# A change to a kernel

A Trainium2 kernel in raw Bass. Each change is traced through the code before it is run; then its result is given, and at the end why.

## The inputs

From the reference program:

~~~python
D_MODEL = 1024
BATCH = 1
SEQ = 256
DEPTH = 2
MLSTM_HEADS = 4
MLSTM_QK_DIM = 128
MLSTM_V_DIM = 256
MLSTM_CHUNK = 64
CONV_K = 4
SB_HEADS = 16
SB_HEAD_DIM = D_MODEL // SB_HEADS
Q_BLOCK = 128
N_EXPERTS = 64
TOP_K = 8
N_GROUPS = 8
TOPK_GROUPS = 4
EXPERT_FF = 128
SHARED_FF = 256
ROUTED_SCALE = 2.5
EPS = 1e-6
MLSTM_QK = MLSTM_HEADS * MLSTM_QK_DIM
MLSTM_V = MLSTM_HEADS * MLSTM_V_DIM
SB_WIDTH = SB_HEADS * SB_HEAD_DIM
IN_WIDTH = 2 * MLSTM_QK + 2 * MLSTM_V + 2 * MLSTM_HEADS + 3 * SB_WIDTH + 2 * D_MODEL
kernel_name = 'hybrid_mlstm_stickbreak_moe'
_drawn_inputs = setup_inputs
def setup_inputs(seed: int = 0) -> dict:
    key = jax.random.key(seed)
    ks = jax.random.split(key, 24)
    nrm = lambda k, shape, sc: jax.random.normal(k, shape, jnp.float32) * sc
    E, F, FS = N_EXPERTS, EXPERT_FF, SHARED_FF
    return {
        'x': nrm(ks[0], (BATCH, SEQ, D_MODEL), 1.0),
        'c': nrm(ks[1], (BATCH, D_MODEL), 1.0),
        'ada_w': nrm(ks[2], (DEPTH, D_MODEL, 6 * D_MODEL), 0.5 * D_MODEL ** -0.5),
        'ada_b': nrm(ks[3], (DEPTH, 6 * D_MODEL), 0.02),
        'norm1_w': 1.0 + nrm(ks[4], (DEPTH, D_MODEL), 0.05),
        'w_in': nrm(ks[5], (DEPTH, D_MODEL, IN_WIDTH), D_MODEL ** -0.5),
        'conv_w': nrm(ks[6], (DEPTH, CONV_K, 2 * MLSTM_QK), CONV_K ** -0.5),
        'conv_b': nrm(ks[7], (DEPTH, 2 * MLSTM_QK), 0.02),
        'm_igate_b': nrm(ks[8], (DEPTH, MLSTM_HEADS), 0.1),
        'm_fgate_b': 3.0 + nrm(ks[9], (DEPTH, MLSTM_HEADS), 0.5),
        'm_norm_w': 1.0 + nrm(ks[10], (DEPTH, MLSTM_V), 0.05),
        'w_proj_a': nrm(ks[11], (DEPTH, MLSTM_V, D_MODEL), MLSTM_V ** -0.5),
        'w_proj_b': nrm(ks[12], (DEPTH, SB_WIDTH, D_MODEL), SB_WIDTH ** -0.5),
        'w_out': nrm(ks[13], (DEPTH, D_MODEL, D_MODEL), D_MODEL ** -0.5),
        'norm2_w': 1.0 + nrm(ks[14], (DEPTH, D_MODEL), 0.05),
        'router_w': nrm(ks[15], (DEPTH, D_MODEL, E), D_MODEL ** -0.5),
        'router_b': nrm(ks[16], (DEPTH, E), 0.01),
        'w_gate': nrm(ks[17], (DEPTH, E, D_MODEL, F), D_MODEL ** -0.5),
        'w_up': nrm(ks[18], (DEPTH, E, D_MODEL, F), D_MODEL ** -0.5),
        'w_down': nrm(ks[19], (DEPTH, E, F, D_MODEL), F ** -0.5),
        'sh_gate': nrm(ks[20], (DEPTH, D_MODEL, FS), D_MODEL ** -0.5),
        'sh_up': nrm(ks[21], (DEPTH, D_MODEL, FS), D_MODEL ** -0.5),
        'sh_down': nrm(ks[22], (DEPTH, FS, D_MODEL), FS ** -0.5),
        'final_norm_w': 1.0 + nrm(ks[23], (D_MODEL,), 0.05),
    }
def setup_inputs(seed=0):
    import zlib
    import numpy as np
    out = dict(_drawn_inputs(seed))
    spreads = {}
    factors = {'conv_b': 4.56, 'm_igate_b': 64.0}
    for name, (base, spread) in spreads.items():
        noise = np.random.default_rng([zlib.crc32(name.encode()), seed]).standard_normal(out[name].shape)
        drawn = base * np.exp(spread * noise) if base else spread * noise
        out[name] = __import__('jax').numpy.asarray(drawn.astype(out[name].dtype))
    for name, factor in factors.items():
        out[name] = (out[name] * factor).astype(out[name].dtype)
    return out
~~~

## The kernel

This version passes the check below. Parts that the changes do not touch are left out, as marked.

~~~python
from contextlib import ExitStack
import concourse.bass as bass
from concourse import mybir
F32 = mybir.dt.float32
F32R = mybir.dt.float32r
ALU = mybir.AluOpType
ACT = mybir.ActivationFunctionType
AX = mybir.AxisListType
P = 128
EPS = 1e-6
ROUTED_SCALE = 2.5
TOP_K, TOPK_GROUPS, N_GROUPS = 8, 4, 8
RING = 4
AHEAD = RING - 1
MASKED = -1e30
FAR = 3e38
# ... lines 17 to 23 stand in the diff
def hold(eng, sem):
    eng.sem_inc(sem, 1)
class Steps:
    def __init__(self, eng, sem, per_layer):
        self.eng, self.sem, self.per_layer = eng, sem, per_layer
# ... lines 29 to 36 left out
    def link(self, ins):
        self.count(ins)
        self.wait_for(self.k)
def trunk(nc, x, c, ada_w, ada_b, norm1_w, w_in, conv_w, conv_b, m_igate_b, m_fgate_b, m_norm_w,
          w_proj_a, w_proj_b, w_out, norm2_w, router_w, router_b, w_gate, w_up, w_down,
          sh_gate, sh_up, sh_down, final_norm_w, gates_dram, out):
    _, T, D = x.shape
    L = ada_w.shape[0]
    TB, KB = T // P, D // P
    E, FF = w_gate.shape[1], w_gate.shape[3]
    H = m_igate_b.shape[1]
    QK = conv_w.shape[2] // (2 * H)
    V = w_proj_a.shape[1] // H
    DH = 64
    NPAIR = D // (2 * DH)
# ... lines 52 to 55 left out
    EG = E // N_GROUPS
    CAUSAL = T + P
    PAIRS_IT, SB_U = 4, 16
    SBQ = [1, 4, 8, 12]
    ML_U = 8
    PJ_U = 4
# ... lines 62 to 65 left out
    g_out = g_pj + KB // 2 * PJ_U // RING
    g_moe = g_out + 3
    g_post = g_moe + E * 3 // RING
    GL = g_post + 1
    NVAL = NPAIR // 2 + H
    with ExitStack() as ctx:
        def sb(name, shape, dt=F32):
            return ctx.enter_context(nc.sbuf_tensor(name, shape, dt))
        def sem(name):
            return ctx.enter_context(nc.semaphore(name))
        PS = ctx.enter_context(nc.psum_tensor("PS", [P, 8, 512], F32))
# ... lines 77 to 81 left out
        x_sb = sb("x_sb", [P, TB, D])
        h_hi = sb("h_hi", [P, KB, T], F32R)
        h_lo = sb("h_lo", [P, KB, T], F32R)
        hm_hi = sb("hm_hi", [P, KB, T], F32R)
        hm_lo = sb("hm_lo", [P, KB, T], F32R)
        hs_hi = sb("hs_hi", [P, KB, T], F32R)
# ... lines 88 to 94 stand in the diff
        h_full = gb_sb[:, 0:4, :].rearrange("p (a b) t -> p a (b t)", a=2)
        zt = sb("zt", [P, 2, CAUSAL])
        sp = sb("sp", [P, 2, CAUSAL])
        sp_hi = sb("sp_hi", [P, 2, CAUSAL], F32R)
        sp_lo = sb("sp_lo", [P, 2, CAUSAL], F32R)
# ... lines 100 to 105 stand in the diff
        v_hi = sb("v_hi", [P, TB, VA], F32R)
        v_lo = sb("v_lo", [P, TB, VA], F32R)
        sv_hi = sb("sv_hi", [P, TB, 2 * P], F32R)
        sv_lo = sb("sv_lo", [P, TB, 2 * P], F32R)
        qk_pad = sb("qk_pad", [P, 2, NT - 1 + T])
        conv = sb("conv", [P, 2, T])
        sig = sb("sig", [P, 2, T])
        mo_sb = sb("mo_sb", [P, 2, T])
# ... lines 114 to 116 left out
        ident = sb("ident", [P, P])
        ident_r = sb("ident_r", [P, P], F32R)
        ones = sb("ones", [P, P])
        negmask = sb("negmask", [P, P], F32R)
        negtri = sb("negtri", [P, P], F32R)
        negones = sb("negones", [P, P], F32R)
# ... lines 123 to 126 left out
        NROW = NT * KB + 2 * KB
        par_rows = sb("par_rows", [NROW, P])
        par = sb("par", [P, NROW])
# ... lines 130 to 135 left out
        st = sb("st", [P, 8, 2])
        rb = sb("rb", [P, E])
        sc = sb("sc", [P, TB, E])
        sel = sb("sel", [P, TB, E])
        rep = sb("rep", [P, TB, E])
        gts = sb("gts", [P, TB, E])
        m8 = sb("m8", [P, TB, N_GROUPS, 8])
        gp = sb("gp", [P, TB, 16])
# ... lines 144 to 150 stand in the diff
        r_i, r_f, r_b, r_m, r_t, r_e = rows
        w_s0, w_s1 = M_sb, att[:].rearrange("p a b -> p (a b)")[:, 0:H * P].rearrange("p (h t) -> p h t", h=H)
        S_f, S_hi, S_lo = sp[:, 0, :], sp_hi[:, 0, :], sp_lo[:, 0, :]
# ... lines 154 to 170 left out
        adan_used = sem("adan_used")
# ... lines 172 to 178 stand in the diff
        h_ready = sem("h_ready")
# ... lines 180 to 189 left out
        g_ready = sem("g_ready")
        qkhi_ready = sem("qkhi_ready")
        qk_ready = sem("qk_ready")
        vhi_ready = sem("vhi_ready")
        v_ready = sem("v_ready")
        z_done = sem("z_done")
        ln_ready = sem("ln_ready")
# ... lines 197 to 200 left out
        att_ready = sem("att_ready")
# ... lines 202 to 226 left out
        sg_ready = sem("sg_ready")
# ... lines 228 to 235 stand in the diff
        gT_stored = sem("gT_stored")
# ... lines 237 to 244 left out
        pool_held, pe_held, dve_held = sem("pool_held"), sem("pe_held"), sem("dve_held")
# ... lines 246 to 253 stand in the diff
            def load(src, g, i, width=1024):
                sp_e.wait_ge(lo_ready, g * RING + i + 1)
                sp_e.dma_start(raw[:, i % RING, 0:width].rearrange("p (k n) -> p k n", n=src.shape[-1]),
# ... lines 257 to 327 left out
        def _(pool):
# ... lines 329 to 385 left out
            with pool.Fori(0, L) as l:
# ... lines 387 to 401 left out
                load_small(g1_sb[:], ada_b[ds(l), 2 * D:3 * D].to_broadcast([P, D]))
                load_small(rb[:], router_b[ds(l), :].to_broadcast([P, E]))
                assert len(small) == N_SMALL
                pool.wait_ge(mix_added, l * 8 + 4)
                hold(pool, pool_held)
                pool.dma_start(g2_sb[:], ada_b[ds(l), 5 * D:6 * D].to_broadcast([P, D])).then_inc(g2_loaded, 16)
                conditioning(l, 1)
                pool.wait_ge(w_ready, l * (2 * H) + 2 * H)
                hold(pool, pool_held)
# ... lines 411 to 414 left out
                pool.wait_ge(gT_ready, l * 1 + 1)
                hold(pool, pool_held)
                pool.dma_start(gates_dram, gT).then_inc(gT_stored, 16)
# ... lines 418 to 452 left out
        def _(act):
            act.wait_ge(c_loaded, 16)
            nc.scalar.activation(c_sb[:, 1, :], c_sb[:, 0, :], ACT.Sigmoid).then_inc(sig_ready, 1)
            def split(g, i, width=1024):
                act.wait_ge(unit_used, g * RING + i + 1)
                act.wait_ge(raw_loaded[i % RING], (g + i // RING + 1) * 16)
                nc.scalar.activation(w_hi[:, i % RING, 0:width], raw[:, i % RING, 0:width], ACT.Copy
# ... lines 460 to 483 stand in the diff
                act.wait_ge(row_v, l * 3 + 3)
                nc.scalar.activation(r_t, r_t, ACT.Exp, scale=-1.0).then_inc(row_a, 1)
# ... lines 486 to 488 left out
                nc.scalar.activation(r_e, r_e, ACT.Exp, scale=-1.0).then_inc(row_a, 1)
                with act.Fori(0, NPAIR // PAIRS_IT) as it:
                    gi = g + g_sb + it * (SB_U // RING)
# ... lines 492 to 499 stand in the diff
                        act.wait_ge(av_done, n + 1)
                        for a in range(2):
                            q = slice(a * DH, (a + 1) * DH)
                            nc.scalar.activation(hs_hi[q, ds(jj), :],
                                                 PS[q, 3:4, a * T:(a + 1) * T], ACT.Copy).then_inc(hshi_ready, 1)
                    def ga_part(i, jj, bank=2):
                        split(gi, i + AHEAD)
                        used(gi, i)
                        nc.scalar.activation(ga_sb[:, ds(jj), :], PS[:, bank:bank + 1, 0:T], ACT.Copy).then_inc(g_evac, 1)
                    for j in range(PAIRS_IT):
                        n, u = pr + j, SBQ[j]
                        split(gi, u + AHEAD)
                        split(gi, u + 1 + AHEAD)
                        used(gi, u + 1)
                        nc.scalar.activation(qk_hi[:, 0, :], PS[:, 0, 0:T], ACT.Copy, scale=DH ** -0.5
                                             ).then_inc(qkhi_ready, 1)
                        nc.scalar.activation(qk_hi[:, 1, :], PS[:, 0, T:2 * T], ACT.Copy).then_inc(qkhi_ready, 1)
                        if j:
                            par2 = (j - 1) % 2
                            att_part(n - 1)
                        split(gi, u + 2 + AHEAD)
                        if j % 2:
                            used(gi, u + 2)
# ... lines 523 to 529 stand in the diff
                        act.wait_ge(ln_ready, n * 3 + 2)
                        nc.scalar.activation(zt[:], zt[:], ACT.Ln, bias=1.0).then_inc(ln_ready, 1)
# ... lines 532 to 534 left out
                    par2 = (PAIRS_IT - 1) % 2
# ... lines 536 to 543 left out
                for h in range(H):
                    nc.scalar.activation(w_s1[:, h, :], M_sb[:, h, P:T], ACT.Exp, bias=ucol[:, 1, h:h + 1],
                                         scale=-1.0).then_inc(w_ready, 1)
# ... lines 547 to 550 left out
                with act.Fori(0, H) as it:
# ... lines 552 to 576 left out
                    for t in range(TB):
                        nc.scalar.activation(hmn[:, t, :], PS[:, 4 + t, 0:V], ACT.Square, scale=st[:, 2, t:t + 1],
                                             accum_out=st[:, 3, t:t + 1]).then_inc(sq_ready, 1)
# ... lines 580 to 585 left out
                with act.Fori(0, KB // 2) as it:
                    gi = g + g_pj + it * (PJ_U // RING)
                    for b in range(2):
# ... lines 589 to 591 left out
                        nc.scalar.activation(sig[:, 0, :], ga_sb[:, ds(it * 2 + b), :].rearrange("p a t -> p (a t)"),
                                             ACT.Sigmoid).then_inc(sg_ready, 1)
                        nc.scalar.activation(sig[:, 1, :], gb_sb[:, ds(it * 2 + b), :].rearrange("p a t -> p (a t)"),
                                             ACT.Sigmoid).then_inc(sg_ready, 1)
                        split(gi, 2 * b + 2 + AHEAD)
                        act.wait_ge(yf_ready, n + 3)
                        nc.scalar.activation(h_hi[:, ds(it * 2 + b), :], y1.rearrange("p (a t) -> p a t", a=1),
# ... lines 599 to 609 stand in the diff
                    used(gi, i)
                    nc.scalar.activation(sig[:, par, :], PS[:, 6 + par, 0:T], ACT.Silu).then_inc(silu_ready, 1)
                    act.wait_ge(hid_full, n + 4)
                    nc.scalar.activation(hid_hi[:, par, :], conv[:, par, :], ACT.Copy).then_inc(hidhi_ready, 1)
                split(g + g_out, 11 + AHEAD)
                hidden(l * EV, 1, g + g_out, 11)
                with act.Fori(0, E // EXP_IT) as it:
                    gi = g + g_moe + it * 3
                    for e in range(EXP_IT):
                        split(gi, 3 * e + AHEAD)
                        split(gi, 3 * e + 1 + AHEAD)
                        hidden(l * EV + it * EXP_IT + (e + 1), e % 2, gi, 3 * e + 1)
# ... lines 622 to 629 stand in the diff
            link = steps.link
# ... lines 631 to 633 left out
            dve.sem_inc(yf_ready, 2)
# ... lines 635 to 640 stand in the diff
            v.tensor_tensor(cond[:], c_sb[:, 0, :], c_sb[:, 1, :], ALU.mult).then_inc(row_v, 1)
# ... lines 642 to 650 left out
            def split(g, i, width=1024):
                dve.wait_ge(hi_ready, g * RING + i + 1)
                s = i % RING
                v.tensor_tensor(w_lo[:, s, 0:width], raw[:, s, 0:width], w_hi[:, s, 0:width].bitcast(F32),
                                ALU.subtract).then_inc(lo_ready, 1)
            def used(g, i):
                dve.wait_ge(unit_used, g * RING + (i + 1 + RING))
            def rsqrt(a, y, t):
                link(v.tensor_scalar(y.bitcast(mybir.dt.int32), a.bitcast(mybir.dt.int32), -0.5, 1597463007.0,
                                     ALU.mult, ALU.add))
                for i in range(3):
                    link(v.scalar_tensor_tensor(t, y, -0.5, y, ALU.mult, ALU.mult))
# ... lines 663 to 676 stand in the diff
                        dve.wait_ge(h_ready, n * 4 + (b - 1))
# ... lines 678 to 697 left out
            with dve.Fori(0, L) as l:
# ... lines 699 to 728 left out
                with dve.Fori(0, NPAIR // PAIRS_IT) as it:
# ... lines 730 to 741 left out
                    for j in range(PAIRS_IT):
                        n, u = pr + j, SBQ[j]
                        split(gi, u + AHEAD)
                        split(gi, u + 1 + AHEAD)
                        dve.wait_ge(qkhi_ready, l * (2 * NPAIR + H) + (it * (2 * PAIRS_IT) + 2 * j) + 2)
                        v.scalar_tensor_tensor(qk_lo[:, 0, :], PS[:, 0, 0:T], DH ** -0.5, qk_hi[:, 0, :].bitcast(F32),
                                               ALU.mult, ALU.subtract)
                        v.tensor_tensor(qk_lo[:, 1, :], PS[:, 0, T:2 * T], qk_hi[:, 1, :].bitcast(F32),
                                        ALU.subtract).then_inc(qk_ready, 1)
                        if j:
                            att_part(n - 1)
                        split(gi, u + 2 + AHEAD)
                        if j % 2:
                            dve.wait_ge(vhi_ready, l * NVAL + it * (PAIRS_IT // 2) + (j // 2 + 1))
                            v.tensor_tensor(sv_lo[:].rearrange("p a b -> p (a b)"), PS[:, 1, :],
# ... lines 757 to 763 stand in the diff
                        dve.wait_ge(sphi_ready, n + 1)
                        v.tensor_tensor(sp_lo[:], sp[:], sp_hi[:].bitcast(F32), ALU.subtract).then_inc(splo_ready, 1)
# ... lines 766 to 783 left out
                with dve.Fori(0, H) as it:
# ... lines 785 to 808 left out
                    dve.wait_ge(sig_ready, n + 2)
                    link(v.scalar_tensor_tensor(conv[:, 0, :], conv[:, 0, :], QK ** -0.5, sig[:, 0, :],
                                                ALU.mult, ALU.mult))
                    v.tensor_tensor(conv[:, 1, :], conv[:, 1, :], sig[:, 1, :], ALU.mult).then_inc(qkf_ready, 1)
                    dve.wait_ge(qkhi_ready, l * (2 * NPAIR + H) + it + (2 * NPAIR + 1))
                    v.tensor_tensor(qk_lo[:], conv[:], qk_hi[:].bitcast(F32), ALU.subtract).then_inc(qk_ready, 1)
                    dve.wait_ge(vhi_ready, l * NVAL + it + (NPAIR // 2 + 1))
                    v.tensor_tensor(v_lo[:, :, 0:V], PS[:, 1, :].rearrange("p (a v) -> p a v", v=V),
                                    v_hi[:, :, 0:V].bitcast(F32), ALU.subtract).then_inc(v_ready, 1)
# ... lines 818 to 863 left out
                with dve.Fori(0, KB // 2) as it:
                    gi = g + g_pj + it * (PJ_U // RING)
                    steps.at(l * ND + n_ada + it * 4)
                    for b in range(2):
# ... lines 868 to 875 left out
                        v.tensor_tensor(y1, y1, y2, ALU.add).then_inc(yf_ready, 1)
                        dve.wait_ge(yhi_ready, n + 1)
                        v.tensor_tensor(h_lo[:, ds(it * 2 + b), :], y1.rearrange("p (a t) -> p a t", a=1),
                                        h_hi[:, ds(it * 2 + b), :].bitcast(F32), ALU.subtract).then_inc(y_ready, 1)
                n_pj = n_ada + KB // 2 * 4
                steps.at(l * ND + n_pj)
# ... lines 882 to 903 stand in the diff
                    for q in range(N_GROUPS):
                        ins = v.max(m8[:, t, q, :], sel[:, t, q * EG:(q + 1) * EG])
# ... lines 906 to 917 left out
# ... lines 918 to 929 stand in the diff
                link(ins)
                hold(dve, dve_held)
# ... lines 932 to 942 left out
                def hidden(n, par, gate):
                    dve.wait_ge(silu_ready, n + 1)
                    ins = v.tensor_tensor(conv[:, par, :], sig[:, par, :], PS[:, 6 + par, T:2 * T], ALU.mult)
                    if gate is not None:
                        link(ins)
                        ins = v.tensor_tensor(conv[:, par, :], conv[:, par, :], gate_b[:, gate, :], ALU.mult)
                    ins.then_inc(hid_full, 1)
# ... lines 950 to 959 stand in the diff
                    steps.at(l * ND + n_moe + it * EXP_IT)
                    for e in range(EXP_IT):
                        split(gi, 3 * e + AHEAD)
                        split(gi, 3 * e + 1 + AHEAD)
                        if e % 2 == 0:
                            dve.wait_ge(gate_loaded[e // 2], (l * (E // EXP_IT) + it + 1) * 16)
                        hidden(l * EV + it * EXP_IT + (e + 1), e % 2, e)
                        split(gi, 3 * e + 2 + AHEAD)
                n_post = n_moe + E
# ... lines 969 to 977 stand in the diff
                                              h_full[:, h, :], ALU.add)
                        ins.then_inc(mix_added, 1)
                        dve.wait_ge(mix_added, l * 8 + (9 + 2 * t + h))
# ... lines 981 to 990 left out
        def _(pe):
            mm = nc.tensor.matmul
            pe.sem_inc(unit_used, RING)
            pe.wait_ge(consts, N_CONST)
            def three(out, a, b, start, stop, check=False):
# ... lines 996 to 1001 stand in the diff
                return [w[:, s, 0:nk * n].rearrange("p (k n) -> p k n", n=n) for w in (w_hi, w_lo)]
            def feat_major(g, i, out, rhs=None):
                w = unit(g, i, P)
                rh, rl = rhs or (h_hi, h_lo)
                for k in range(KB):
                    ins = three(out, (w[0][:, k, :], w[1][:, k, :]), (rh[:, k, :], rl[:, k, :]), k == 0, k == KB - 1)
                ins.then_inc(unit_used, 1)
            def token_major(g, i, q):
                w = unit(g, i, V, 4)
                for t in range(TB):
                    for k in range(4):
                        kk = 4 * q + k
                        ins = three(PS[:, 1, t * V:(t + 1) * V],
                                    (h_hi[:, kk, t * P:(t + 1) * P], h_lo[:, kk, t * P:(t + 1) * P]),
                                    (w[0][:, k, :], w[1][:, k, :]), kk == 0 and t == 0, kk == KB - 1)
# ... lines 1017 to 1026 stand in the diff
                for k in range(KB):
                    ins = mm(PS[:, bank, out_col + k:out_col + k + 1], ada_acc[:, off + k:off + D:KB], ones[:, 0:1],
# ... lines 1029 to 1035 left out
            with pe.Fori(0, L) as l:
# ... lines 1037 to 1045 left out
                for a in range(2):
                    for k in range(KB):
                        if a == 0 and k % 2 == 0:
                            pe.wait_ge(h_ready, l * 8 + (k // 2 + 1))
# ... lines 1050 to 1053 left out
                with pe.Fori(0, NPAIR // PAIRS_IT) as it:
                    gi = g + g_sb + it * (SB_U // RING)
# ... lines 1056 to 1092 stand in the diff
                        feat_major(gi, u, PS[:, 0, 0:T])
                        feat_major(gi, u + 1, PS[:, 0, T:2 * T])
# ... lines 1095 to 1119 left out
                with pe.Fori(0, H) as it:
# ... lines 1121 to 1125 left out
                    token_major(gi, 3, 0)
# ... lines 1127 to 1136 stand in the diff
                    pe.wait_ge(s_ready, n + 2)
                    pe.wait_ge(g_ready, l * 2 + 1)
                    for t in range(TB):
                        for s in range(t + 1):
                            col = t * P if s == 0 else T
# ... lines 1142 to 1164 left out
                for i in range(8):
# ... lines 1166 to 1168 left out
                    for t in range(TB):
                        bank = (6 if i < 4 else 0) + t
                        for k in range(2):
# ... lines 1172 to 1187 stand in the diff
                    feat_major(g, i + 1, PS[:, 6 + par, T:2 * T])
                def down(g, i, n, par, stop=False):
                    w = unit(g, i, 512, 2)
                    pe.wait_ge(hid_ready, n + 1)
                    for t in range(TB):
                        for h in range(2):
# ... lines 1194 to 1216 stand in the diff
        "w_proj_a", "w_proj_b", "w_out", "norm2_w", "router_w", "router_b", "w_gate", "w_up", "w_down",
# ... lines 1218 to 1235 left out
~~~

## The check

Each version is built for the chip and then run in the instruction-level simulator with its race detector on. The run must end, and the outputs must be finite and agree with the reference within bounds. A version can fail by a data race, a semaphore race, a deadlock, NaN or inf, wrong values, a read of memory that it has not written, or a refusal by the build. The simulator fills memory that was never written with NaN and refuses most reads of bytes that still belong to an earlier tile. The race detector takes semaphore waits and drains, with what follows from them, as order. Queue order serves between TensorE's matmuls and transposes, except in the row-tile case below; on another engine it does not order a compute instruction's write after an earlier compute instruction's read, whatever the distance. It also counts as data races, when nothing orders them, two engines on one PSUM bank and 32-partition quadrant, reads included; two matmuls from different row tiles of one tiling mode into one bank and quadrant; and two Pool instructions in which different Q7 cores both read or both write the same 16 partitions, the cores being counted from each operand's start partition. A wait on an engine's compute instruction covers its earlier compute instructions. Most reads of SBUF or PSUM bytes last written under another tensor's name are refused, padding included.

## Change 1, to the kernel above

~~~diff
--- before.py
+++ after.py
@@ -17,7 +17,7 @@
 N_SMALL = 11
 N_CONST = 17
 N_HEAD = 22
-STEPS = 227
+STEPS = 230
 LEXP = "natural_log_exp_and_others"
 def ds(i, n=1):
     return bass.ds(i, n)
@@ -88,7 +88,7 @@
         hs_lo = sb("hs_lo", [P, KB, T], F32R)
         ga_sb = sb("ga_sb", [P, KB, T])
         gb_sb = sb("gb_sb", [P, KB, T])
-        xn = ga_sb[:].rearrange("p a b -> p (a b)").rearrange("p (t d) -> p t d", t=TB)
+        squares = ga_sb[:].rearrange("p a b -> p (a b)").rearrange("p (t d) -> p t d", t=TB)
         g1_sb = sb("g1_sb", [P, D])
         g2_sb = sb("g2_sb", [P, D])
         ada0_raw = [ada_raw[:, 0, :], ada_raw[:, 1, :], gb_sb[:].rearrange("p a b -> p (a b)")]
@@ -100,6 +100,8 @@
         att = sb("att", [P, 2, CAUSAL])
         att_hi = sb("att_hi", [P, 2, CAUSAL], F32R)
         att_lo = sb("att_lo", [P, 2, CAUSAL], F32R)
+        ztf, spf, spf_hi, spf_lo, attf, attf_hi, attf_lo = [w[:].rearrange("p a b -> p (a b)") for w in (
+            zt, sp, sp_hi, sp_lo, att, att_hi, att_lo)]
         qk_hi = sb("qk_hi", [P, 2, T], F32R)
         qk_lo = sb("qk_lo", [P, 2, T], F32R)
         VA = V + 2
@@ -144,7 +146,8 @@
         gr = sb("gr", [P, TB, 16])
         t8 = sb("t8", [P, TB, 8])
         gm = sb("gm", [P, 2, TB, N_GROUPS])
-        gT = mo_sb[0:E, 0, :]
+        gT, scT = mo_sb[0:E, 0, :], mo_sb[0:E, 1, :]
+        diag = sig[:, :, 0:P]
         row_keep = [conv[0:H, 0, :], conv[0:H, 1, :], mo_sb[0:H, 1, :]]
         rows = [sp[0:H, 0, 0:T], att[0:H, 0, 0:T], sp[0:H, 1, 0:T], att[0:H, 1, 0:T],
                 zt[0:H, 0, 0:T], zt[0:H, 1, 0:T]]
@@ -172,7 +175,7 @@
         g2_loaded = sem("g2_loaded")
         consts = sem("consts")
         ss_done = sem("ss_done")
-        xn_ready = sem("xn_ready")
+        diag_ready = sem("diag_ready")
         tr_done = sem("tr_done")
         hf_ready = sem("hf_ready")
         hhi_ready = sem("hhi_ready")
@@ -228,8 +231,10 @@
         yf_ready = sem("yf_ready")
         yhi_ready = sem("yhi_ready")
         y_ready = sem("y_ready")
+        bank_done = sem("bank_done")
         mix_added = sem("mix_added")
         rt_ready = sem("rt_ready")
+        sc_turned = sem("sc_turned")
         gts_ready = sem("gts_ready")
         gt_done = sem("gt_done")
         gT_ready = sem("gT_ready")
@@ -246,8 +251,10 @@
         EV = E + 2
         ND = STEPS
         block = ctx.enter_context(nc.Block())
-        def dram_rows(w, l):
-            return w[ds(l)].rearrange("o a b -> (o a) b")
+        BY_ROWS = [(0, 0), (0, 1), (1, 0), (1, 1)]
+        BY_HALVES = [(0, 0), (1, 0), (0, 1), (1, 1)]
+        def scores_bank(par):
+            return PS[:, 4 + 2 * par:6 + 2 * par, :].rearrange("p a b -> p (a b)")[:, 0:2 * CAUSAL]
         @block.sync
         def _(sp_e):
             sp_e.dma_start(x_sb[:], x.rearrange("o (t p) d -> p (o t) d", p=P)).then_inc(x_loaded, 16)
@@ -460,24 +467,23 @@
                                      ).then_inc(hi_ready, 1)
             def used(g, i):
                 act.wait_ge(unit_used, g * RING + (i + 1 + RING))
-            def norm_in(n, whole=None):
-                for t in range(TB):
-                    if whole:
-                        act.wait_ge(mix_added, whole[t])
-                    nc.scalar.activation(xn[:, t, :], x_sb[:, t, :], ACT.Square,
-                                         accum_out=st[:, 0, t:t + 1]).then_inc(ss_done, 1)
+            def norm_in(order, whole):
+                for t, h in order:
+                    act.wait_ge(mix_added, whole)
+                    whole = whole + 1
+                    nc.scalar.activation(squares[:, t, h * 512:(h + 1) * 512], x_sb[:, t, h * 512:(h + 1) * 512],
+                                         ACT.Square, accum_out=st[:, h, t:t + 1]).then_inc(ss_done, 1)
             def norm_hi(n):
                 for b in range(4):
                     act.wait_ge(hf_ready, n * 4 + (b + 1))
                     nc.scalar.activation(h_hi[:, 2 * b:2 * b + 2, :], h_full[:, b % 2, :].rearrange(
                         "p (k t) -> p k t", t=T), ACT.Copy).then_inc(hhi_ready, 1)
-            act.wait_ge(mix_added, 4)
             with act.Fori(0, L) as l:
                 g = l * GL
                 split(g, 0, 2 * H * KB)
                 split(g, 1)
                 split(g, 2)
-                norm_in(l * 2, [l * 8 + 2, l * 8 + 4])
+                norm_in(BY_ROWS, l * 8 + 1)
                 norm_hi(l * 2)
                 split(g, 3)
                 nc.scalar.preload_act_table_set(LEXP)
@@ -492,8 +498,7 @@
                     pr = l * NPAIR + it * PAIRS_IT
                     def att_part(n):
                         act.wait_ge(l_done, n + 1)
-                        zb = PS[:, 4 + 2 * par2:6 + 2 * par2, 0:CAUSAL]
-                        nc.scalar.activation(att[:], zb, ACT.Exp).then_inc(att_ready, 1)
+                        nc.scalar.activation(attf, scores_bank(par2), ACT.Exp).then_inc(att_ready, 1)
                         act.wait_ge(att_ready, n + 1)
                         nc.scalar.activation(att_hi[:], att[:], ACT.Copy).then_inc(atthi_ready, 1)
                     def av_part(n, jj):
@@ -523,7 +528,7 @@
                             nc.scalar.activation(sv_hi[:].rearrange("p a b -> p (a b)"), PS[:, 1, :], ACT.Copy
                                                  ).then_inc(vhi_ready, 1)
                         act.wait_ge(z_done, n + 1)
-                        nc.scalar.activation(zt[:], PS[:, 4 + 2 * (j % 2):6 + 2 * (j % 2), 0:CAUSAL], ACT.Abs
+                        nc.scalar.activation(ztf, scores_bank(j % 2), ACT.Abs
                                              ).then_inc(ln_ready, 1)
                         act.wait_ge(ln_ready, n * 3 + 1)
                         nc.scalar.activation(zt[:], zt[:], ACT.Exp, scale=-1.0).then_inc(ln_ready, 1)
@@ -599,11 +604,11 @@
                                              ACT.Copy).then_inc(yhi_ready, 1)
                 for i in range(8):
                     split(g + g_out, i + 1 + AHEAD, E * KB if i + 1 + AHEAD == 9 else 1024)
+                norm_in(BY_HALVES, l * 8 + 5)
                 split(g + g_out, 9 + AHEAD)
-                norm_in(l * 2 + 1, [l * 8 + 7, l * 8 + 8])
                 norm_hi(l * 2 + 1)
                 used(g + g_out, 9)
-                nc.scalar.activation(sc[:], PS[:, 4, 0:TB * E].rearrange("p (t e) -> p t e", e=E), ACT.Sigmoid
+                nc.scalar.activation(scT, PS[0:E, 4, 0:T], ACT.Sigmoid
                                      ).then_inc(rt_ready, 1)
                 split(g + g_out, 10 + AHEAD)
                 def hidden(n, par, gi, i):
@@ -622,8 +627,7 @@
                         split(gi, 3 * e + 2 + AHEAD)
                 split(g + g_post, AHEAD)
                 hidden(l * EV + (E + 1), 0, g + g_post, 1)
-            act.wait_ge(mix_added, L * 8 + 4)
-            norm_in(L * 2)
+            norm_in(BY_ROWS, L * 8 + 1)
         @block.vector
         def _(dve):
             steps = Steps(dve, dve_step, ND)
@@ -635,6 +639,7 @@
             dve.sem_inc(hm_ready, 1)
             dve.sem_inc(y_ready, 1)
             dve.sem_inc(hid_full, 3)
+            dve.wait_ge(consts, N_CONST)
             dve.wait_ge(x_loaded, 16)
             dve.sem_inc(mix_added, 4)
             dve.wait_ge(sig_ready, 1)
@@ -663,14 +668,15 @@
                     link(v.tensor_tensor(t, t, a, ALU.mult))
                     link(v.scalar_tensor_tensor(a if i == 2 else y, t, 1.5, y, ALU.add, ALU.mult))
             def rstd(n):
-                dve.wait_ge(ss_done, n * 2 + 2)
-                link(v.tensor_scalar(st[:, 1, :], st[:, 0, :], 1.0 / D, EPS, ALU.mult, ALU.add))
+                dve.wait_ge(ss_done, n * 4 + 4)
+                link(v.tensor_tensor(st[:, 1, :], st[:, 0, :], st[:, 1, :], ALU.add))
+                link(v.tensor_scalar(st[:, 1, :], st[:, 1, :], 1.0 / D, EPS, ALU.mult, ALU.add))
                 rsqrt(st[:, 1, :], st[:, 7, :], st[:, 6, :])
             def norm(n):
                 rstd(n)
                 for t in range(TB):
-                    v.tensor_scalar(xn[:, t, :], x_sb[:, t, :], st[:, 1, t:t + 1], None, ALU.mult
-                                    ).then_inc(xn_ready, 1)
+                    v.tensor_scalar(diag[:, t, :], ident[:], st[:, 1, t:t + 1], None, ALU.mult
+                                    ).then_inc(diag_ready, 1)
             def modulated(n, which):
                 def full(b):
                     if b >= 2:
@@ -757,7 +763,7 @@
                                             sv_hi[:].rearrange("p a b -> p (a b)").bitcast(F32),
                                             ALU.subtract).then_inc(v_ready, 1)
                         dve.wait_ge(ln_ready, n * 3 + 3)
-                        v.scalar_tensor_tensor(sp[:], PS[:, 4 + 2 * (j % 2):6 + 2 * (j % 2), 0:CAUSAL], 0.0, zt[:],
+                        v.scalar_tensor_tensor(spf, scores_bank(j % 2), 0.0, ztf,
                                                ALU.max, ALU.add).then_inc(sp_ready, 1)
                         dve.wait_ge(sp_ready, n + 1)
                         v.tensor_copy(sp_hi[:], sp[:]).then_inc(sphi_ready, 1)
@@ -882,22 +888,26 @@
                 for i in range(8):
                     split(g + g_out, i + 1 + AHEAD, E * KB if i + 1 + AHEAD == 9 else 1024)
                     if i % 4 == 3:
-                        used(g + g_out, i + 1)
                         h = i // 4
                         for t in range(TB):
+                            if t == 0:
+                                dve.wait_ge(bank_done, l * 5 + (h + 1))
+                            else:
+                                used(g + g_out, i + 1)
                             bank = (6 if h == 0 else 0) + t
                             link(v.tensor_tensor(h_full[:, t, :], PS[:, bank, :], g1_sb[:, h * 512:(h + 1) * 512],
                                                  ALU.mult))
                             v.tensor_tensor(x_sb[:, t, h * 512:(h + 1) * 512], x_sb[:, t, h * 512:(h + 1) * 512],
                                             h_full[:, t, :], ALU.add).then_inc(mix_added, 1)
                             dve.wait_ge(mix_added, l * 8 + (5 + 2 * h + t))
+                norm(l * 2 + 1)
                 split(g + g_out, 9 + AHEAD)
-                norm(l * 2 + 1)
                 modulated(l * 2 + 1, 1)
                 split(g + g_out, 10 + AHEAD)
-                dve.wait_ge(rt_ready, l * 1 + 1)
+                dve.wait_ge(sc_turned, l * 1 + 1)
+                v.tensor_copy(sc[:].rearrange("p t e -> p (t e)"), PS[:, 5, 0:TB * E])
                 for t in range(TB):
-                    ins = v.tensor_tensor(sel[:, t, :], sc[:, t, :], rb[:], ALU.add)
+                    ins = v.tensor_tensor(sel[:, t, :], PS[:, 5, t * E:(t + 1) * E], rb[:], ALU.add)
                 link(ins)
                 hold(dve, dve_held)
                 for t in range(TB):
@@ -918,12 +928,12 @@
                 link(ins)
                 link(v.tensor_tensor(gm[:, 0, :, :], gr[:, :, 0:N_GROUPS], gp[:, :, 0:N_GROUPS], ALU.not_equal))
                 link(v.tensor_scalar(gm[:, 1, :, :], gm[:, 0, :, :], -1.0, -MASKED, ALU.add, ALU.mult))
-                for t in range(TB):
-                    for q in range(N_GROUPS):
-                        e = slice(q * EG, (q + 1) * EG)
-                        ins = v.tensor_scalar(sel[:, t, e], sel[:, t, e], gm[:, 0, t, q:q + 1], gm[:, 1, t, q:q + 1],
-                                              ALU.mult, ALU.add)
-                link(ins)
+                by_group = sel[:].rearrange("p t (q e) -> p (t q) e", e=EG)
+                def each(i):
+                    return gm[:, i, :, :].rearrange("p t (q o) -> p (t q) o", o=1).to_broadcast([P, TB * N_GROUPS, EG])
+                link(v.tensor_tensor(by_group, by_group, each(0), ALU.mult))
+                link(v.tensor_tensor(by_group, by_group, each(1), ALU.add))
+                split(g + g_out, 11 + AHEAD)
                 hold(dve, dve_held)
                 for t in range(TB):
                     ins = v.max(t8[:, t, :], sel[:, t, :])
@@ -950,10 +960,9 @@
                     dve.wait_ge(hidhi_ready, n + 1)
                     v.tensor_tensor(hid_lo[:, par, :], conv[:, par, :], hid_hi[:, par, :].bitcast(F32),
                                     ALU.subtract).then_inc(hid_ready, 1)
-                split(g + g_out, 11 + AHEAD)
                 hidden(l * EV, 1, None)
                 dve.wait_ge(gt_done, l * 1 + 1)
-                v.tensor_copy(gT, PS[0:E, 5, 0:T]).then_inc(gT_ready, 1)
+                v.tensor_copy(gT, PS[0:E, 4, 0:T]).then_inc(gT_ready, 1)
                 n_moe = n_pj + steps.k
                 with dve.Fori(0, E // EXP_IT) as it:
                     gi = g + g_moe + it * 3
@@ -969,9 +978,12 @@
                 steps.at(l * ND + n_post)
                 split(g + g_post, AHEAD)
                 hidden(l * EV + (E + 1), 0, None)
-                used(g + g_post, 3)
                 for t in range(TB):
                     for h in range(2):
+                        if 2 * t + h < 3:
+                            dve.wait_ge(bank_done, l * 5 + (2 * t + h + 3))
+                        else:
+                            used(g + g_post, 3)
                         link(v.tensor_tensor(h_full[:, h, :], PS[:, 2 * t + h, :], g2_sb[:, h * 512:(h + 1) * 512],
                                              ALU.mult))
                         ins = v.tensor_tensor(x_sb[:, t, h * 512:(h + 1) * 512], x_sb[:, t, h * 512:(h + 1) * 512],
@@ -996,6 +1008,10 @@
                 mm(out, a[0], b[0], start=start, stop=False, skip_group_check=True)
                 mm(out, a[0], b[1], start=False, stop=False, skip_group_check=True)
                 return mm(out, a[1], b[0], start=False, stop=stop, skip_group_check=True)
+            def two(w):
+                return w.rearrange("p (a t) -> p a t", a=2)
+            def twice(w):
+                return w.to_broadcast([w.shape[0], 2, w.shape[2]])
             def unit(g, i, n, nk=KB):
                 pe.wait_ge(lo_ready, g * RING + (i + 1 + RING))
                 s = i % RING
@@ -1017,10 +1033,11 @@
                 ins.then_inc(unit_used, 1)
             def turn(n):
                 for t in range(TB):
-                    pe.wait_ge(xn_ready, n * 2 + (t + 1))
+                    pe.wait_ge(diag_ready, n * 2 + (t + 1))
                     for k in range(KB):
                         col = (k % 2) * T + t * P
-                        ins = nc.tensor.transpose(PS[:, k // 2, col:col + P], xn[:, t, k:D:KB], ident[:])
+                        ins = mm(PS[:, k // 2, col:col + P], x_sb[:, t, k:D:KB], diag[:, t, :], start=True, stop=True,
+                                 skip_group_check=True)
                         if t == 1 and k % 2:
                             ins.then_inc(tr_done, 1)
             def ones_cols(off, out_col, bank):
@@ -1056,37 +1073,35 @@
                     pr = l * NPAIR + it * PAIRS_IT
                     def scores(n, j):
                         pe.wait_ge(qk_ready, l * (NPAIR + H) + (it * PAIRS_IT + j) + 1)
+                        o0, o1 = PS[:, 4 + 2 * (j % 2), :], PS[:, 5 + 2 * (j % 2), :]
                         for a in range(2):
                             q = slice(a * DH, (a + 1) * DH)
-                            bank = 4 + 2 * (j % 2) + a
-                            for s in range(TB):
-                                o = PS[:, bank, s * T:s * T + T - s * P]
-                                three(o, (qk_hi[q, 1, s * P:(s + 1) * P], qk_lo[q, 1, s * P:(s + 1) * P]),
-                                      (qk_hi[q, 0, s * P:T], qk_lo[q, 0, s * P:T]), s == 0, False)
-                                ins = mm(PS[:, bank, s * T:s * T + P], ident_r[:], negmask[:], start=False, stop=False,
-                                         skip_group_check=True)
+                            three(o0[:, a * T:(a + 1) * T], (qk_hi[q, 1, 0:P], qk_lo[q, 1, 0:P]),
+                                  (qk_hi[q, 0, :], qk_lo[q, 0, :]), a == 0, False)
+                            three(two(o1)[:, :, a * P:(a + 1) * P], (qk_hi[q, 1, P:T], qk_lo[q, 1, P:T]),
+                                  (twice(qk_hi[q, 0:1, P:T]), twice(qk_lo[q, 0:1, P:T])), a == 0, False)
+                        for o in (two(o0)[:, :, 0:P], two(o1[:, 0:T])):
+                            ins = mm(o, ident_r[:], twice(negmask[:].rearrange("p (a t) -> p a t", a=1)), start=False,
+                                     stop=False, skip_group_check=True)
                         ins.then_inc(z_done, 1)
                     def sums(n, j):
                         pe.wait_ge(splo_ready, n + 1)
-                        for a in range(2):
-                            bank = 4 + 2 * (j % 2) + a
-                            for w in (sp_hi, sp_lo):
-                                mm(PS[:, bank, 0:T], negtri[:], w[:, a, 0:T], start=False, stop=False, skip_group_check=True)
-                                mm(PS[:, bank, T:CAUSAL], negtri[:], w[:, a, T:CAUSAL], start=False, stop=False,
-                                   skip_group_check=True)
-                                ins = mm(PS[:, bank, P:T], negones[:], w[:, a, T:CAUSAL], start=False, stop=w is sp_lo,
-                                         skip_group_check=True)
+                        o0, o1 = PS[:, 4 + 2 * (j % 2), :], PS[:, 5 + 2 * (j % 2), :]
+                        for w in (spf_hi, spf_lo):
+                            mm(o0, negtri[:], w[:, 0:2 * T], start=False, stop=False, skip_group_check=True)
+                            mm(two(o0)[:, :, P:T], negones[:], two(w[:, 2 * T:2 * CAUSAL]), start=False,
+                               stop=w is spf_lo, skip_group_check=True)
+                            ins = mm(o1[:, 0:T], negtri[:], w[:, 2 * T:2 * CAUSAL], start=False, stop=w is spf_lo,
+                                     skip_group_check=True)
                         ins.then_inc(l_done, 1)
                     def values(n, j):
                         pe.wait_ge(v_ready, l * NVAL + it * (PAIRS_IT // 2) + (j // 2 + 1))
                         pe.wait_ge(attlo_ready, n + 1)
                         f = slice(j % 2 * P, (j % 2 + 1) * P)
-                        for a in range(2):
-                            o = PS[:, 3, a * T:(a + 1) * T]
-                            three(o, (sv_hi[:, 0, f], sv_lo[:, 0, f]),
-                                  (att_hi[:, a, 0:T], att_lo[:, a, 0:T]), True, False)
-                            ins = three(o[:, P:T], (sv_hi[:, 1, f], sv_lo[:, 1, f]),
-                                        (att_hi[:, a, T:CAUSAL], att_lo[:, a, T:CAUSAL]), False, True)
+                        o = PS[:, 3, :]
+                        three(o, (sv_hi[:, 0, f], sv_lo[:, 0, f]), (attf_hi[:, 0:2 * T], attf_lo[:, 0:2 * T]), True, False)
+                        ins = three(two(o)[:, :, P:T], (sv_hi[:, 1, f], sv_lo[:, 1, f]),
+                                    (two(attf_hi[:, 2 * T:2 * CAUSAL]), two(attf_lo[:, 2 * T:2 * CAUSAL])), False, True)
                         ins.then_inc(av_done, 1)
                     for j in range(PAIRS_IT):
                         n, u = pr + j, SBQ[j]
@@ -1127,10 +1142,10 @@
                     token_major(gi, 4, 1)
                     feat_major(gi, 5, PS[:, 2, 0:T])
                     pe.wait_ge(qk_ready, l * (NPAIR + H) + it + (NPAIR + 1))
-                    for s in range(TB):
-                        b = slice(s * P, (s + 1) * P)
-                        ins = three(PS[:, 3, s * T:s * T + T - s * P], (qk_hi[:, 1, b], qk_lo[:, 1, b]),
-                                    (qk_hi[:, 0, s * P:T], qk_lo[:, 0, s * P:T]), True, True)
+                    three(PS[:, 3, 0:T], (qk_hi[:, 1, 0:P], qk_lo[:, 1, 0:P]), (qk_hi[:, 0, :], qk_lo[:, 0, :]),
+                          True, False)
+                    ins = three(two(PS[:, 3, T:2 * T]), (qk_hi[:, 1, P:T], qk_lo[:, 1, P:T]),
+                                (twice(qk_hi[:, 0:1, P:T]), twice(qk_lo[:, 0:1, P:T])), False, True)
                     ins.then_inc(s_done, 1)
                     feat_major(gi, 6, PS[:, 2, T:2 * T])
                     pe.wait_ge(v_ready, l * NVAL + it + (NPAIR // 2 + 1))
@@ -1172,16 +1187,16 @@
                             kk = 2 * q + k
                             ins = three(PS[:, bank, :], (h_hi[:, kk, t * P:(t + 1) * P], h_lo[:, kk, t * P:(t + 1) * P]),
                                         (w[0][:, k, :], w[1][:, k, :]), kk == 0, kk == KB - 1)
+                        if q == 3 and t == 0:
+                            ins.then_inc(bank_done, 1)
                     ins.then_inc(unit_used, 1)
                 turn(l * 2 + 1)
                 w = unit(g + g_out, 9, E)
-                for t in range(TB):
-                    for k in range(KB):
-                        if t == 0 and k % 2 == 0:
-                            pe.wait_ge(h_ready, l * 8 + (k // 2 + 5))
-                        ins = three(PS[:, 4, t * E:(t + 1) * E],
-                                    (h_hi[:, k, t * P:(t + 1) * P], h_lo[:, k, t * P:(t + 1) * P]),
-                                    (w[0][:, k, :], w[1][:, k, :]), k == 0, k == KB - 1)
+                for k in range(KB):
+                    if k % 2 == 0:
+                        pe.wait_ge(h_ready, l * 8 + (k // 2 + 5))
+                    ins = three(PS[0:E, 4, 0:T], (w[0][:, k, :], w[1][:, k, :]), (h_hi[:, k, :], h_lo[:, k, :]),
+                                k == 0, k == KB - 1)
                 ins.then_inc(unit_used, 1)
                 def hidden(g, i, par):
                     feat_major(g, i, PS[:, 6 + par, 0:T])
@@ -1194,23 +1209,31 @@
                             ins = three(PS[:, 2 * t + h, :],
                                         (hid_hi[:, par, t * P:(t + 1) * P], hid_lo[:, par, t * P:(t + 1) * P]),
                                         (w[0][:, h, :], w[1][:, h, :]), False, stop)
+                            if stop and 2 * t + h < 3:
+                                ins.then_inc(bank_done, 1)
                     ins.then_inc(unit_used, 1)
                     return ins
-                hidden(g + g_out, 10, 1)
+                feat_major(g + g_out, 10, PS[:, 7, 0:T])
+                pe.wait_ge(rt_ready, l * 1 + 1)
+                hold(pe, pe_held)
+                for t in range(TB):
+                    ins = nc.tensor.transpose(PS[:, 5, t * E:(t + 1) * E], scT[:, t * P:(t + 1) * P], ident[0:E, 0:E])
+                ins.then_inc(sc_turned, 1)
+                feat_major(g + g_out, 11, PS[:, 7, T:2 * T])
+                hidden(g + g_moe, 0, 0)
                 for b in range(4):
                     mm(PS[:, b, :], zeros_r[:], h_hi[:, 0:2, :].rearrange("p a b -> p (a b)"), start=True, stop=False,
                        skip_group_check=True)
                 pe.wait_ge(gts_ready, l * 1 + 1)
                 hold(pe, pe_held)
                 for t in range(TB):
-                    ins = nc.tensor.transpose(PS[0:E, 5, t * P:(t + 1) * P], gts[:, t, :], ident[:])
+                    ins = nc.tensor.transpose(PS[0:E, 4, t * P:(t + 1) * P], gts[:, t, :], ident[:])
                 ins.then_inc(gt_done, 1)
                 with pe.Fori(0, E // EXP_IT) as it:
                     gi = g + g_moe + it * 3
                     for e in range(EXP_IT):
-                        hidden(gi, 3 * e, e % 2)
                         down(gi, 3 * e + 2, l * EV + it * EXP_IT + e, 1 - e % 2)
-                hidden(g + g_post, 0, 0)
+                        hidden(gi, 3 * e + 3, 1 - e % 2)
                 down(g + g_post, 2, l * EV + E, 1)
                 down(g + g_post, 3, l * EV + (E + 1), 0, True)
 _INS = ["x", "c", "ada_w", "ada_b", "norm1_w", "w_in", "conv_w", "conv_b", "m_igate_b", "m_fgate_b", "m_norm_w",
~~~

### Trace

1. Hunks in order.
- `STEPS` 227 to 230.
- `xn` renamed `squares` (view of `ga_sb`); flat views `ztf` to `attf_lo`, 768 columns.
- `scT` = `mo_sb[0:64,1,:]`; `diag` = `sig[:,:,0:128]`; semaphores `diag_ready`, `bank_done`, `sc_turned`.
- `scores_bank`: 768 flat columns over banks 4-5 or 6-7.
- ACT: `norm_in` by halves, `ss_done` four per norm; flat Exp and Abs; Sigmoid into `scT`.
- DVE: `consts` wait; `rstd` adds halves; `norm` writes `diag`; `bank_done` waits; `sc` and `sel` from bank 5; broadcast group mask; a `split` moved; `gT` from bank 4.
- PE: `turn` as matmul; `scores`, `sums`, `values` in the new layout; mLSTM scores as one group; `bank_done` increments; router transposed; MoE loop rotated.

2. `STEPS`. The added `link` in `rstd` runs twice a layer (+2). The group mask goes from one `link` to two (+1). 227+3 = 230.

3. `norm_in`. Layer 0, BY_ROWS waits for `mix_added` 1..4, preset to 4 after `x_loaded`. BY_HALVES waits 5..8 for (t0,h0), (t1,h0), (t0,h1), (t1,h1); DVE reaches `5 + 2*h + t` in that order. Layer 1 waits 9..12, matching `9 + 2*t + h`. The last call waits 17..20, the same pattern. `st[:,1,t]` is written by `accum_out`, then read after `ss_done >= n*4+4`. Its earlier reader, the `diag` write, precedes the DVE `mix_added` increment that ACT waits on. Counts agree.

4. Two `then_inc` on one instruction? In the out projection the `bank_done` increment sits on the last matmul of t=0, `unit_used` on that of t=1. In `down`, `bank_done` goes on banks 0..2 and `unit_used` on bank 3. Per layer 2+3 = 5, matching `l*5`; waits 1, 2, then 3, 4, 5. DVE reads bank 6 while PE writes bank 7, bank 0 against 1, and so on: always different banks.

5. `scores`, layout. Bank o0 holds head 0 in columns 0:256 and head 1 in 256:512. Bank o1: `two(o1)[:, :, a*P:(a+1)*P]` writes columns 0:128 and 256:384 for a=0, 128:256 and 384:512 for a=1. Flat columns 512:768 are o1[0:256], head 0 then head 1, as `sums` and `values` read them. `start` is set only for a=0, so a=1 finds clear bits and overwrites. The values are consistent.

6. `scores`, row tiles. `q = slice(a * DH, (a + 1) * DH)` with DH=64: for a=0 the operands start at partition 0, for a=1 at partition 64, each 64 rows. The Trainium skill, "TensorE: Matmul & The Clock Gate", states that the row tile comes from where the operands start in SBUF. So a=0 and a=1 are different row tiles of one tiling mode (64 rows, 128 columns). The removed code had `bank = 4 + 2 * (j % 2) + a`: one bank per row tile. The new code computes o0 and o1 from j alone.

7. Trip l=0, it=0, j=0, in issue order: matmuls 1-3, rows 0-63, bank 4 columns 0:256; 4-6, rows 0-63, bank 5; 7-9, rows 64-127, bank 4 columns 256:512; 10-12, rows 64-127, bank 5. Every output covers 128 partitions, all four quadrants. Is there a wait or drain between a=0 and a=1? The only wait in `scores` is `pe.wait_ge(qk_ready, ...)` before the loop, and `three` is three bare `mm` calls. The check states that queue order does not serve across row tiles and counts two such matmuls into one bank and quadrant as a race. The Trainium skill, "PSUM — Partial Sum Buffer", says disjoint columns do not help and that software must synchronise row tiles. Matmuls 1-3 against 7-9 on bank 4 and 4-6 against 10-12 on bank 5 are unordered on every schedule; j=1 repeats this on banks 6 and 7.

8. Does anything fail before step 7? `turn(0)` comes first. `mm(PS[:, k//2, col:col+P], x_sb[:, t, k:D:KB], diag[:, t, :])` computes x[token, feature] times rstd[token], shape 128 by 128, fp32 on both operands. `diag` is written under `sig` by DVE after the `consts` wait; PE waits for `diag_ready >= n*2+t+1`. `x_sb` is ordered through `mix_added`, `ss_done` and `diag_ready`. Each `start=True` clears bits only and leaves the neighbours' data. The printed `ones_cols` matmul uses a strided fp32 stationary of the same form, and the column-step limit on the skill's TensorE page is a condition of fast weight load. The first later write of `sig` lies in lines left out.

9. Build legality of new operands. `twice(...)` gives a moving operand [64,2,128] with step 0; on a zero step for the moving operand the Trainium skill does not say. Outputs stay inside one bank: o0 is 512 columns. `scores_bank` steps along the partition row across two banks, a read of 768 columns, which stays in the tensor's row. The `sel` add has one PSUM input. The transposes take `scT[:, 128 columns]` on 64 partitions with `ident[0:64,0:64]` into [128,64] fp32. `each(i)` has both SBUF inputs at partition 0. No printed line forces a refusal.

10. Router section. ACT reads bank 4 after `used(g+g_out, 9)`; PE transposes into bank 5 after `rt_ready`; DVE reads bank 5 after `sc_turned`. The `sc` copy is covered by `link(ins)` on the later `sel` add. PE writes the gate transpose into bank 4 after `gts_ready`, which follows `rt_ready` through `sc_turned`. DVE reads it after `gt_done`.

11. Rotated MoE order. PE consumes units 9, 10, 11, MoE 0, 1, then 2 (down), 3, 4, and so on; the last trip's `3*e+3` reaches `g_post` units 0, 1, given four experts a trip. The unit order is unchanged. MoE units 0 and 1 are `g_out` 12 and 13, needing splits 12 and 13, both issued by DVE before routing. Split 14, now inside routing, needs ACT's split 14, which needs unit 10 used; PE finishes unit 10 before the `rt_ready` wait. No cycle appears. `hidden(g+g_moe,0,0)` writes bank 6, last read by DVE in the out projection, which precedes `diag_ready`.

12. mLSTM scores use all 128 rows: columns 0:256, then 256:512 overwriting on clear bits, with 256:384 holding the second block as before.

13. Weighing. The counts and values hold. The one fault that follows from printed lines is step 7: two row tiles writing banks 4 and 5 with no wait, certain at the first stick-breaking pair of layer 0. A build refusal of the zero-step operand is possible but unsupported, and ranks below. The forecast is a data race on a PSUM bank.

Verdict before the run: it fails with a data race (chance of passing: 7 in 100).

### Result

The version failed with a data race.

~~~text
PsumBankConflict: PSUM bank conflict (core 0): PE WRITE(PS) and the earlier PE WRITE(PS) both use PSUM bank 4, partitions 0-31, and nothing orders them: the earlier instruction is PE instruction #156 and engine PE is only synchronized with PE instructions through #129. PSUM collision: two Tensor Engine matmuls from different row tiles (stationary operands at SBUF partitions 0 and 64, tiling mode 64x128) write the same PSUM bank quadrant (partitions 0-127 and 0-127) without ordering. The PE array runs different row tiles of one tiling mode concurrently; on trn2 this is NRT error 1004 (PSUM_COLLISION) at 4 or more fp32 columns per matmul and silently wrong sums at 1-2 columns.
Prior Instruction I-3538 :  PE Matmult out=[dt.float32@PS_set+2048:[[4096, 128], [1, 256]]] in=[dt.float32r@qk_hi_set:[[512, 64], [1, 256]], dt.float32r@qk_lo_set+256:[[512, 64], [1, 128]]] start_tensor_calc=False stop_tensor_calc=False tile_size=(64, 128) tile_position=(0, 0) 
Current Instruction I-3542 :  PE Matmult out=[dt.float32@PS_set+2304:[[4096, 128], [1, 256]]] in=[dt.float32r@qk_hi_set+32768:[[512, 64], [1, 256]], dt.float32r@qk_hi_set+33024:[[512, 64], [1, 128]]] start_tensor_calc=False stop_tensor_calc=False tile_size=(64, 128) tile_position=(64, 0) 
~~~

## Trying a fix

Step 7 found this fault. Instruction I-3538 is the third `three` matmul for a=0 (tile position 0, columns 0:256); I-3542 is a=1 (tile position 64, columns 256:512). Both use bank 4. The repair tried here orders row tiles inside `scores`, keeping the flat layout.

~~~diff
--- before.py
+++ after.py
@@ -197,4 +197,5 @@
         v_ready = sem("v_ready")
         z_done = sem("z_done")
+        row_tile_done = sem("row_tile_done")
         ln_ready = sem("ln_ready")
         sp_ready = sem("sp_ready")
@@ -1079,6 +1080,9 @@
                             three(o0[:, a * T:(a + 1) * T], (qk_hi[q, 1, 0:P], qk_lo[q, 1, 0:P]),
                                   (qk_hi[q, 0, :], qk_lo[q, 0, :]), a == 0, False)
-                            three(two(o1)[:, :, a * P:(a + 1) * P], (qk_hi[q, 1, P:T], qk_lo[q, 1, P:T]),
-                                  (twice(qk_hi[q, 0:1, P:T]), twice(qk_lo[q, 0:1, P:T])), a == 0, False)
+                            ins = three(two(o1)[:, :, a * P:(a + 1) * P], (qk_hi[q, 1, P:T], qk_lo[q, 1, P:T]),
+                                        (twice(qk_hi[q, 0:1, P:T]), twice(qk_lo[q, 0:1, P:T])), a == 0, False)
+                            if a == 0:
+                                ins.then_inc(row_tile_done, 1)
+                                pe.wait_ge(row_tile_done, pr + j + 1)
                         for o in (two(o0)[:, :, 0:P], two(o1[:, 0:T])):
                             ins = mm(o, ident_r[:], twice(negmask[:].rearrange("p (a t) -> p a t", a=1)), start=False,
~~~

The wait on the last a=0 matmul covers all six, so both banks are ordered before a=1. Each pair adds one increment and waits for `pr + j + 1`, counting 1 to 16 over two layers. The increment precedes its own wait in the queue, so it cannot deadlock. The first fault may hide another in the router, the rotated MoE order or left-out lines; their printed counts hold, which favours a pass. Chance of passing: 80 in 100.

The patched version passed the check.

The run confirms that ordering the row tiles ends the report and that the check finds no other fault behind it, though the patched version was not run on a chip. The count of 1 to 16 assumes that each pair calls `scores` once, with its own `j`; those calls stand in left-out lines. The patch cures the fault and keeps the flat layout. It gives up any overlap of the a=0 and a=1 matmuls, including bank 5 for a=0 beside bank 4 for a=1, which needs no order. Restoring one bank per `a` would also mend it, at the price of that layout.

## Why change 1 failed

The rule is in the Trainium skill, "PSUM — Partial Sum Buffer": different row tiles may not write one bank at the same time, and software must synchronise them. The original kernel was protected by `bank = 4 + 2 * (j % 2) + a`.

That page reports the collision on trn2 at 4 or more columns; these matmuls write 256. Three bank-5 matmuls sit between the reported pair, so whether the writes overlap in time on a chip is unsettled.

The trace in hindsight. The forecast of a data race was right. Steps 6 and 7 decided it and hold.

The failing run already settled the doubt of step 9 for the build: the `twice(...)` operands were accepted. The bank 5 pair of step 7 was not reported, since that run stopped first; the wait in the patched version orders it too, because it follows the last a=0 matmul.

The passing run bears out, in the simulator, what the failing run could not reach: the `turn` matmuls of later norms, the router section of step 10 and the rotated order of step 11. Step 8 left the later `sig` write to left-out lines, and step 11 rested on an unprinted `EXP_IT` of four and an unprinted preset of `lo_ready`.

To carry over. When a change repacks matmul outputs into fewer PSUM banks, list for each bank the start partition and row count of every writer's operands, and the 32-partition quadrants that its output covers. Writers from different row tiles of one tiling mode that share a quadrant need separate banks, a wait or an explicit drain, even on disjoint columns.
